# A change to a kernel

A Trainium2 kernel in raw Bass. Each change is traced through the code before it is run; then its result is given, and at the end why.

## The inputs

From the reference program:

~~~python
D_MODEL = 1024
BATCH = 1
SEQ = 512
DEPTH = 1
HEAD_DIM = 64
N_META = 16
BLOCK = 128
NEG_INF = -1e30
SWA_WINDOW = 128
SWA_Q_HEADS = 8
SWA_KV_HEADS = 2
SWA_GROUP = SWA_Q_HEADS // SWA_KV_HEADS
FOX_HEADS = 8
LRU_WIDTH = D_MODEL // 2
LRU_BLOCKS = 8
LRU_BLOCK_DIM = LRU_WIDTH // LRU_BLOCKS
CONV_WIDTH = 4
LRU_C = 8.0
REL_BUCKETS = 32
REL_MAX_DIST = 128
D_FF = ((-(-8 * D_MODEL // 3)) + 255) // 256 * 256
N_BRANCH = 3
SPLIT_SIZES = (
    SWA_Q_HEADS * HEAD_DIM,
    SWA_KV_HEADS * HEAD_DIM,
    SWA_KV_HEADS * HEAD_DIM,
    FOX_HEADS * HEAD_DIM,
    FOX_HEADS * HEAD_DIM,
    FOX_HEADS * HEAD_DIM,
    FOX_HEADS,
    LRU_WIDTH,
    LRU_WIDTH,
    N_BRANCH * D_MODEL,
)
IN_COLS = sum(SPLIT_SIZES)
M_HEADS = 4
M_HEAD_DIM = 128
M_WIDTH = M_HEADS * M_HEAD_DIM
CHUNK = 64
D_HEADS = 4
D_HEAD_DIM = 64
D_V_DIM = 2 * D_HEAD_DIM
D_WIDTH = D_HEADS * D_V_DIM
ROPE_THETA = 500000.0
ROPE_DIM = D_HEAD_DIM // 4
Q_BLOCK = 128
N_GROUPS = 4
TOP_K = 2
EPS = 1e-6
def setup_inputs(seed=0):
    out = dict(first_inputs(seed))
    for name, value in second_inputs(seed + 1).items():
        if name != "x":
            out[name + "_2"] = value
    return out
def setup_inputs(seed=0):
    import zlib
    import numpy as np
    out = dict(_drawn_inputs(seed))
    spreads = {}
    factors = {'norm_mix': 3.549,
     'swa_sinks': 64.0,
     'lru_b_r': 8.0,
     'lru_b_i': 8.0,
     'norm1_w_2': 4.739,
     'b_igate_2': 193.353,
     'conv_b_2': 52.608,
     'mlstm_norm_w_2': 18.208,
     'q_norm_w_2': 7.626,
     'k_norm_w_2': 8.0,
     'lam_q1_2': 50.616,
     'lam_k1_2': 50.544,
     'lam_q2_2': 8.0,
     'lam_k2_2': 6.194,
     'subln_w_2': 16.701,
     'b_rg_2': 20.962,
     'b_re_2': 26.088,
     'norm2_w_2': 4.766}
    for name, (base, spread) in spreads.items():
        noise = np.random.default_rng([zlib.crc32(name.encode()), seed]).standard_normal(out[name].shape)
        drawn = base * np.exp(spread * noise) if base else spread * noise
        out[name] = __import__('jax').numpy.asarray(drawn.astype(out[name].dtype))
    for name, factor in factors.items():
        out[name] = (out[name] * factor).astype(out[name].dtype)
    return out
~~~

## The kernel

This version passes the check below. Parts that the changes do not touch are left out, as marked.

~~~python
from contextlib import ExitStack
import numpy as np
import concourse.bass as bass
from concourse import mybir
F32 = mybir.dt.float32
F32R = mybir.dt.float32r
BF16 = mybir.dt.bfloat16
I32 = mybir.dt.int32
U32 = mybir.dt.uint32
ALU = mybir.AluOpType
ACT = mybir.ActivationFunctionType
AX_X = mybir.AxisListType.X
P = 128
D = 1024
KC = D // P
S = 512
M = 16
T = S + M
NB = S // P
DH = 64
W1 = 512
C1 = W1 // P
# ... lines 23 to 25 left out
EPS = 1e-6
SLAB = 2048
RAW, HL, ARAW = 3, 2, 2
BAND = 2 * P
SKEW = 3 * P
NE = 32
NG = 4
EPG = NE // NG
DE = 256
LOST = -1e30
CAP = P // 2
NOV = (2 * S - 1) // (CAP + 1)
BASE = NE // 2 + 1
NPAIR = BASE + NOV - 2
# ... lines 40 to 78 left out
    at, col = 0, {}
    for rows, start in ((ROWS_A, 0), (ROWS_B, P)):
        at = start
# ... lines 82 to 89 left out
    def __call__(self, ins, k=1):
# ... lines 91 to 98 left out
    def slab(name, kind, outs, banks=4):
# ... lines 100 to 111 left out
        slabs.append(dict(name=name, kind=kind, outs=gs, n=n))
# ... lines 113 to 129 left out
        for half in range(2):
# ... lines 131 to 133 left out
    for half in range(2):
        for q in range(2):
            slab(("gate", 2, half, q), "W", feat(("gate", 2), 4 * half + 2 * q, 2, False), 2)
    for half in range(2):
# ... lines 138 to 142 left out
        for _ in range(n):
# ... lines 144 to 161 left out
        for half in range(2):
# ... lines 163 to 166 left out
    for half in range(2):
# ... lines 168 to 171 left out
SLABS, GROUPS, BANK = plan_dense()
SLAB_OF = {s["name"]: s for s in SLABS}
# ... lines 174 to 203 left out
def softmax_units(kind, tiles):
    units = []
    for pair in range(4):
        for i in range(NB):
# ... lines 208 to 212 left out
            for lo, hi in zip(cuts, cuts[1:]):
                for side in range(2):
# ... lines 215 to 220 left out
                        bias = tiles["bias"][:, h, 0:own]
                    else:
# ... lines 223 to 226 left out
                        bias = tiles["bias"][:, h, BAND - (own - first):BAND]
                    keys = tiles["k"][half, pair, first:own] if kind == "fox" else tiles["k"][half, first:own]
                    units.append(dict(kind=kind, pair=pair, side=side, i=i, h=h, q=tiles["q"][half, pair, P * i:P * i + P],
                                      k=keys[:, lo:hi], L=hi - lo,
                                      mask=(own - P - lo) if kind == "fox" and hi == own - first else None,
                                      bias=bias[:, lo:hi], start=lo == 0, end=hi == own - first,
                                      values=[(o - lo, v) for o, v in values if lo <= o < hi]))
    return units
def shared_events():
    mean = dict(ms=1, root=1, rms=1)
    norm = dict(squared=KC, summed=KC, bc=1, **mean)
    split = dict(normed=KC, hi=KC, lo=KC)
# ... lines 239 to 245 stand in the diff
    out = {}
    for family, stages in families:
        before = {}
# ... lines 249 to 252 left out
    for chain, events in CHAINS.items():
# ... lines 254 to 258 left out
CHAINS = dict(
# ... lines 260 to 278 stand in the diff
    ctx = ExitStack()
    with ctx:
        sems, shared = {}, dict(SHARED)
        def S_(name):
            name = shared.get(name, (name, 0))[0]
            if name not in sems:
                sems[name] = ctx.enter_context(nc.semaphore(name))
            return sems[name]
        def when(name, value):
            return S_(name), shared.get(name, (name, 0))[1] + value
        base = (nc.sbuf_base + 63) // 64 * 64
        KB = 1024
        def at(name, kb, shape, dt=F32):
            return nc.alloc_sbuf_tensor_at(name, [P] + list(shape), dt, offset=int(base + kb * KB))[:]
        cst = at("cst", 0, [CTOT])
        pcol = at("pcol", 5.5, [2 * P])
        ones = at("ones", 6.5, [P])
        small = at("small", 7.0, [256])
# ... lines 297 to 303 left out
        rb = at("rb", 9.0, [36])
        stat = at("stat", 9.25, [64])
        hT = at("hT", 10, [KC, S])
# ... lines 307 to 312 left out
        W0 = 99
# ... lines 314 to 338 left out
        merged = at("merged", Z0 + 26.75, [KC, S])
# ... lines 340 to 370 left out
        dP = at("dP", W0 + 60, [2, 2, S])
# ... lines 372 to 406 stand in the diff
        r8 = at("r8", R0 + 10.25, [16, 2, NB])
        later = at("later", R0 + 10.75, [NE])
# ... lines 409 to 411 left out
        gh = at("gh", R0 + 11.0625, [NB, NG])
        eover = at("eover", R0 + 11.125, [NOV + 1], I32)
# ... lines 414 to 421 stand in the diff
        def K(name, w=None):
            return cst[:, CO[name]:CO[name] + (w or CW[name])]
        ident = K("ident")
        wsq = small[:, 208:224].rearrange("p (n j) -> p n j", j=2)
        ada_acc = [K("dist_mask", 256), K("onehot", 256)]
        vfm = [K("dist_mask", 256), K("onehot", 256)]
# ... lines 428 to 433 stand in the diff
            name = s["name"]
# ... lines 435 to 506 left out
        def freed(eng, g):
            b, used = BANK[g]
            eng.wait_ge(*when(f"bank_free{b}", used + 1))
        def merged_at(eng, tag, it):
            if it < KC:
                freed(eng, (("branch" if tag == "m1" else "branch2", 0), it))
# ... lines 513 to 518 stand in the diff
        N_FOX, N_PARTS = len(fox), len(parts)
# ... lines 520 to 591 left out
        def load_expert(sp, t, half, e):
            load_gate_up(sp, t, half, e)
            load_down(sp, t, half, e)
# ... lines 595 to 603 left out
        choice_gap, choice_exp, weight1, weight2 = (r4[:, n, :] for n in (0, 1, 2, 3))
# ... lines 605 to 608 left out
        def _(sp):
# ... lines 610 to 615 left out
            for s in SLABS:
# ... lines 617 to 630 left out
                if s["name"] == ("kf", 1):
                    sp.wait_ge(*when("stage_ready", 8))
                    sp.dma_start(skew.rearrange("(p n) -> p n", p=P), stage.rearrange("p h n -> p (h n)")
                                 ).then_inc(S_("skew_written"), 16)
                if s["name"] == ("branch2", 1, 0):
                    sp.wait_ge(*when("dn_summed", C1))
                    load_expert(sp, 0, 0, 0)
# ... lines 638 to 659 stand in the diff
            with sp.If(more_tiles(sp)):
# ... lines 661 to 663 left out
                for n in range(2):
                    sp.wait_ge(*when(f"y_stored{n}", 16 * len(range(n, NPAIR, 2))))
# ... lines 666 to 675 left out
        def _(pool):
# ... lines 677 to 685 left out
            for g, w in enumerate(("lru_w_r", "lru_w_i")):
                for j in range(2):
                    pool.dma_start(bd[DH * j:DH * j + DH, g, :, DH * j:DH * j + DH],
                                   a[w][0].rearrange("(c j) i o -> j i c o", j=2)[j]).then_inc(S_("bd_landed"), 16)
# ... lines 690 to 692 left out
                                    pattern=[[1, P]], channel_multiplier=-1).then_inc(S_("pool_set"), 1)
# ... lines 694 to 699 stand in the diff
# ... lines 700 to 705 left out
            def scatter(t):
                pool.wait_ge(*when("y_even", t + 1))
                pool.wait_ge(*when("y_odd", t + 1))
# ... lines 709 to 714 stand in the diff
            gather(1)
            for t in range(BASE):
# ... lines 717 to 727 left out
        def _(act):
            chain = Count(S_("act_chain"))
            def link(ins):
                chain(ins)
                act.wait_ge(chain.sem, chain.n)
# ... lines 733 to 987 left out
            def evacuate(s, gs):
                k = s["name"][0]
                for g in gs:
# ... lines 991 to 1004 left out
                    elif k == "gate2":
                        b, c = g[0][1], g[1]
# ... lines 1007 to 1012 stand in the diff
# ... lines 1013 to 1042 left out
                    elif k == "qf":
                        act.wait_ge(*when("skew_written", 16))
# ... lines 1045 to 1050 stand in the diff
                if name in LRU_AFTER:
                    lru_gates(LRU_AFTER.index(name))
                if k == "ffu":
                    for c in (2 * name[1], 2 * name[1] + 1):
                        freed(act, ("ffu", c))
                        nc.scalar.activation(FH[:, c, :], ftmp[:, c % 2, :], ACT.Copy).then_inc(S_("f_hi"), 1)
                if k in ("wo", "wo2"):
                    tag = "n_ffn" if k == "wo" else "n_two"
                    for c in (2 * name[1], 2 * name[1] + 1):
                        freed(act, (k, c))
                        if k == "wo2" and c >= 4:
# ... lines 1062 to 1067 stand in the diff
                        c = 2 * name[1] + c + (C1 if k == "km" else 0)
# ... lines 1069 to 1078 left out
            for s in W_SLABS:
# ... lines 1080 to 1103 left out
                elif not any(f[0][0]["h"] <= s["h"] <= f[-1][0]["h"] for f in (MIX_FLOW, FLOW2)):
                    begin(s)
# ... lines 1106 to 1135 stand in the diff
                    act.wait_ge(*when("y_done", t - 1))
                nc.scalar.activation(AT[:, t % 2, :], bank(2, 2 * P), ACT.Copy).then_inc(S_("at_ready"), 1)
# ... lines 1138 to 1164 left out
        def _(dve):
            V = nc.vector
            chain = Count(S_("dve_chain"))
            def link(ins):
                chain(ins)
                dve.wait_ge(chain.sem, chain.n)
# ... lines 1171 to 1271 left out
            def norm_apply(tag, src, gcols, split, out_name=None, shift=None, dst=None):
                dve.wait_ge(*when(tag + "_summed", KC))
                V.tensor_scalar(stat[:, 40:44], bank(4, 4), 1.0 / D, EPS, ALU.mult, ALU.add).then_inc(S_(tag + "_ms"), 1)
                inverse(tag, stat[:, 44:48])
                dve.wait_ge(*when(tag + "_bc", 1))
                for n in range(KC):
                    if split:
                        if n >= 2:
                            dve.wait_ge(*when(tag + "_lo", n - 1))
                        V.scalar_tensor_tensor(nout[:, n % 2, :], src[:, n, :], gcols[:, n:n + 1], bank(5), ALU.mult, ALU.mult
                                               ).then_inc(S_(tag + "_normed"), 1)
                        m = n - 1
                        if m >= 0:
                            norm_lo(tag, m, shift)
                    elif shift is not None:
                        link(V.scalar_tensor_tensor(dst[:, n, :], src[:, n, :], gcols[:, n:n + 1], bank(5), ALU.mult, ALU.mult))
                        V.tensor_scalar(dst[:, n, :], dst[:, n, :], shift[:, n:n + 1], None, ALU.add).then_inc(S_(out_name), 1)
                    else:
                        V.scalar_tensor_tensor(dst[:, n, :], src[:, n, :], gcols[:, n:n + 1], bank(5), ALU.mult, ALU.mult
                                               ).then_inc(S_(out_name), 1)
                if split:
                    norm_lo(tag, KC - 1, shift)
# ... lines 1294 to 1375 left out
                V.tensor_tensor(qkm[:, 0, h, :], bank(4), d, ALU.mult).then_inc(S_("ml_h"), 1)
# ... lines 1377 to 1529 left out
            def ada_sums(s):
# ... lines 1531 to 1536 left out
                for c in range(1, KC):
                    ins = V.scalar_tensor_tensor(acc, w[:, c, :], col("c_2", c), acc, ALU.mult, ALU.add)
                    if c < KC - 1:
# ... lines 1540 to 1545 stand in the diff
                dve.wait_ge(*when("mod_ready", 1))
# ... lines 1547 to 1559 left out
            def begin(s, split=True):
# ... lines 1561 to 1570 left out
                if name == ("ffo", 0):
# ... lines 1572 to 1578 stand in the diff
                if name == ("gate", 0, 0, 0):
# ... lines 1580 to 1587 left out
                if name == ("wo2", 0):
                    for n in range(KC):
# ... lines 1590 to 1595 stand in the diff
            def evacuate(s, gs):
                k = s["name"][0]
                for g in gs:
# ... lines 1599 to 1609 left out
                    elif k == "branch2":
# ... lines 1611 to 1614 left out
                        dst = tile if b else merged2(c)
# ... lines 1616 to 1620 left out
                    elif k in ("wo", "wo2", "ffo"):
                        src = ready(g)
                        n = g[1]
                        if k == "wo2":
                            ins = V.scalar_tensor_tensor(hT[:, n, :], src, gate1[:, n:n + 1], hT[:, n, :], ALU.mult, ALU.add)
# ... lines 1626 to 1631 stand in the diff
                        gg = ("ffg", c)
                        dve.wait_ge(*when(f"bank_free{BANK[gg][0]}", BANK[gg][1] + 1))
                        V.tensor_tensor(ftmp[:, c % 2, :], ftmp[:, c % 2, :], src, ALU.mult).then_inc(S_(f"bank_free{BANK[g][0]}"), 1)
# ... lines 1635 to 1658 left out
            def end(s):
# ... lines 1660 to 1688 left out
                if name == ("if", 0):
# ... lines 1690 to 1695 stand in the diff
                if s["kind"] == "A":
# ... lines 1697 to 1729 left out
                elif not any(f[0][0]["h"] <= s["h"] <= f[-1][0]["h"] for f in FLOWS):
# ... lines 1731 to 1750 stand in the diff
                link(V.tensor_tensor(cand, x, peak.unsqueeze(2).to_broadcast(w), ALU.is_ge))
# ... lines 1752 to 1757 left out
            V.tensor_tensor(gd, gl, gmax.unsqueeze(2).to_broadcast([P, NB, NG]), ALU.subtract).then_inc(S_("group_gap"), 1)
# ... lines 1759 to 1767 left out
            V.tensor_tensor(choice_gap, m2_, m1_, ALU.subtract).then_inc(S_("choice_gap"), 1)
            V.tensor_tensor(both, ohs[:, 0], ohs[:, 1], ALU.add).then_inc(S_("choices"), 1)
# ... lines 1770 to 1815 left out
            link(V.tensor_tensor(ovm, K("expert", NOV).unsqueeze(2).to_broadcast([P, NOV, NE]),
                                 incl.unsqueeze(1).to_broadcast([P, NOV, NE]), ALU.is_ge))
# ... lines 1818 to 1821 left out
            V.tensor_copy(eover[:, 0:NOV], ends).then_inc(S_("overflow_ready"), 1)
# ... lines 1823 to 1825 left out
            V.scalar_tensor_tensor(tok, found, -1.0, gaps, ALU.add, ALU.add).then_inc(S_("tokens_ready"), 1)
            dve.wait_ge(*when("group_exp", 1))
            dve.wait_ge(*when("choice_exp", 1))
            link(V.tensor_reduce(pg, ge, AX_X, ALU.add))
            link(V.tensor_scalar(weight2, choice_exp, 1.0, None, ALU.add))
# ... lines 1831 to 1846 stand in the diff
            def y_copy(t):
# ... lines 1848 to 1850 left out
                V.tensor_copy(Yt[:, t % 2, 512:], bank(5)).then_inc(S_("y_odd"), 1)
# ... lines 1852 to 1861 left out
            dve.wait_ge(*when("g2_even", 1))
            dve.wait_ge(*when("g2_odd", 1))
            for t in range(NB):
                y = yg[:, t, 0:D]
# ... lines 1866 to 1872 stand in the diff
            MM = nc.tensor.matmul
            def take(g):
                b, used = BANK[g]
                if used:
                    pe.wait_ge(*when(f"bank_free{b}", used))
# ... lines 1878 to 1882 left out
            def pieces(s):
# ... lines 1884 to 1935 left out
            def head_sums(tag, src):
                for n in range(C1):
# ... lines 1938 to 1940 left out
                    ins.then_inc(S_(tag + "_summed"), 1)
            def head_spread(tag, b):
                pe.wait_ge(*when(tag + "_rms", 1))
                for c in range(C1):
                    for t in range(NB):
# ... lines 1946 to 1966 stand in the diff
                    ins = MM(bank(6, 1, 2 * i + j), ada_acc[i % 2][:, P * j:P * j + P], ones[:, 0:1], start=True, stop=True)
# ... lines 1968 to 1979 left out
            def ml_spread(h):
# ... lines 1981 to 1985 left out
# ... lines 1986 to 1993 stand in the diff
# ... lines 1994 to 2116 left out
            def mix_piece(at_):
# ... lines 2118 to 2147 left out
                if at_ in t_at:
# ... lines 2149 to 2153 left out
                    for m in (n, n + 1):
                        for j, (lo, v) in enumerate(parts[m]["values"]):
                            ins = nc.tensor.transpose(bank(5 + m % 2, P, P * j), Sb[:, m % 4, lo:lo + P], ident)
# ... lines 2157 to 2167 stand in the diff
            pe.wait_ge(*when("rows_landed", 16 * len(ROWS_A)))
            nc.tensor.transpose(bank(7, na), rowsA[0:na], ident[0:na, 0:na]).then_inc(S_("col_mm"), 1)
# ... lines 2170 to 2243 left out
            def end(s):
                name = s["name"]
# ... lines 2246 to 2255 stand in the diff
                if name == ("xc", 0):
                    pe.wait_ge(*when("params", PARAMS))
                    nc.tensor.transpose(bank(5, nb), rowsB[0:nb], ident[0:nb, 0:nb]).then_inc(S_("col_b_mm"), 1)
# ... lines 2259 to 2275 left out
            for s in SLABS:
# ... lines 2277 to 2313 left out
                elif s["name"][0] == "ffo":
                    begin(s)
# ... lines 2316 to 2370 stand in the diff
            def transpose_act(t):
# ... lines 2372 to 2376 left out
                ins.then_inc(S_("ta_done"), 1)
# ... lines 2378 to 2385 stand in the diff
                    for half in halves(t):
# ... lines 2387 to 2429 left out
~~~

## The check

Each version is built for the chip and then run in the instruction-level simulator with its race detector on. The run must end, and the outputs must be finite and agree with the reference within bounds. A version can fail by a data race, a semaphore race, a deadlock, NaN or inf, wrong values, a read of memory that it has not written, or a refusal by the build. The simulator fills memory that was never written with NaN and refuses most reads of bytes that still belong to an earlier tile.

## Change 1, to the kernel above

~~~diff
--- before.py
+++ after.py
@@ -239,7 +239,7 @@
     families = [
         ("norm", [("n_ffn", dict(norm, **split)), ("n_fin", norm), ("n_one", dict(bc=1, **mean, **split)),
                   ("mn", dict(squared=C1, summed=C1, bc=C1, **mean)),
-                  ("dn", dict(squared=C1, summed=C1, bc=C1, **mean)), ("n_two", norm)]),
+                  ("dn", dict(squared=C1, summed=C1, bc=C1, **mean)), ("n_two", dict(squared=KC, summed=KC, **mean))]),
         ("merge", [("m1", dict(oh=3 * C1, ol=3 * C1, merged=2 * KC, hi=KC, lo=KC)),
                    ("m2", dict(oh=2, ol=2, merged=KC, hi=KC, lo=KC))]),
     ]
@@ -260,19 +260,19 @@
     act_steps=[("rms1", 2), ("identb_ready", 1), ("xt_copied", 8), ("umh_ready", 1), ("lam_exp", 1), ("forget_ln", 1),
                ("lru_tanh", 4), ("lru_sqrt", 4), ("cum_copied", 8), ("f_hi", FC), ("lam_exps", 1),
                ("if_ln", 1), ("if_g4", 1), ("if_ready", 1), ("sincos", 2), ("ml_absden", 4), ("df_out", 4),
-               ("logits_copied", 1), ("h2t_copied", 8), ("choice_exp", 1), ("xtm_even", 4), ("g2_even", 1), ("y1_scaled", 4)],
+               ("xtm_copied", 8), ("h2t_copied", 4), ("choice_exp", 1), ("g2_even", 1), ("y1_scaled", 4)],
     dve_steps=[("xs_ready", 5), ("cols", 1), ("ul_ready", 8), ("um_ready", 1), ("uml_ready", 1),
                ("lam_abs", 1), ("lru_cols", 1), ("cols_b", 1), ("stage_ready", 8), ("conv_ready", 4), ("cum_ready", 2), ("lru_psum_read", 4), ("lru_scanned", 4), ("lru_done", 4),
                ("ada_summed", 24), ("mod_ready", 1), ("lam_prod", 2), ("h_final", 8), ("if_cum", 1),
                ("if_guard", 1), ("if_negm", 1), ("angles", 1), ("ml_h", 4), ("ml_gated", 4), ("qk_roped", 8), ("df_normed", 4),
-               ("h2_ready", 8), ("group_gap", 1), ("choice_gap", 1), ("choices", 1), ("spots_ready", 1),
-               ("overflow_ready", 1), ("tokens_ready", 1), ("choice_weights", 1), ("xtm_odd", 4), ("g2_odd", 1), ("out_ready", 4)],
+               ("router_scaled", 1), ("group_gap", 1), ("choice_gap", 1), ("choices", 1), ("spots_ready", 1),
+               ("overflow_ready", 1), ("tokens_ready", 1), ("choice_weights", 1), ("g2_odd", 1), ("out_ready", 4)],
     pe_steps=[("col_mm", 1), ("us_ready", 8), ("um_mm", 1), ("col_b_mm", 1), ("dist_mm", 8),
               ("lru_mm", 4), ("cum_rows", 8), ("ada_used", 24),
-              ("ffo_used", 10), ("lam_sums", 2), ("if_g", 1), ("if_cols", 1), ("qk_swap", 8), ("router_mm", 1), ("logits_ready", 1),
-              ("h2_major", 8), ("spots_used", 1), ("x_major", 8), ("g2_mm", 1)],
-    sp_moves=[("skew_written", 16), ("sbias_landed", 128), ("h2_stored", 64), ("out_stored", 64)],
-    pool_moves=[("bd_landed", 64), ("pos_landed", 16)],
+              ("ffo_used", 10), ("lam_sums", 2), ("if_g", 1), ("if_cols", 1), ("qk_swap", 8), ("router_mm", 1),
+              ("x_major", 8), ("g2_mm", 1), ("spots_used", 1)],
+    sp_moves=[("skew_written", 16), ("sbias_landed", 128), ("out_stored", 64)],
+    pool_moves=[("bd_landed", 64), ("pos_landed", 16), ("gs_written", 32), ("gs_landed", 32)],
 )
 SHARED = shared_events()
 def build_program(nc, a, out):
@@ -372,35 +372,35 @@
         dPT = at("dPT", W0 + 68, [2, S])
         hsqd = at("hsqd", W0 + 74, [C1, S])
         gsig2 = [at(f"gsig2{n}", W0 + 92.8125 + 8 * n, [4, S]) for n in range(2)]
+        gsT = at("gsT", W0 + 102, [2 * P])
         merged2a = at("merged2a", W0, [4, S])
         merged2b = at("merged2b", W0 + 40, [4, S])
         OH2 = at("OH2", W0 + 8, [C1, S], F32R)
         OL2 = at("OL2", W0 + 16, [C1, S], F32R)
         sq2 = at("sq2", W0, [4, S])
-        WE = [at(f"WE{n}", kb, [KC * 2 * DE + 2 * D]) for n, kb in enumerate((159.8125, 183.8125, 111.8125, 135.8125, 59, 83))]
+        WE = [at(f"WE{n}", kb, [KC * 2 * DE + 2 * D]) for n, kb in enumerate((159.8125, 183.8125, 135.8125, 35, 59, 83))]
         XT = at("XT", 10, [2, KC * P])
         sA = at("sA", 18, [2, DE])
         AT = at("AT", 20, [2, 2 * P])
         g2row = at("g2row", 22, [D])
-        h2t = at("h2t", 26, [NB, D])
         Xg = at("Xg", 26, [2, D])
-        Yt = at("Yt", 34, [2, D])
-        xtm = at("xtm", 42, [NB, D])
-        iota = at("iota", 58, [P])
-        H2 = at("H2", 83, [KC, S])
+        xtm = at("xtm", 111.8125, [NB, D])
+        h2t = at("h2t", 127.8125, [2, D])
+        Yt = at("Yt", 127.8125, [2, D])
+        iota = at("iota", 110.8125, [P])
         yg = at("yg", 159.8125, [NB, 2 * D])
+        T0 = 26
         R0 = 99
-        lgT = at("lgT", R0, [S])
-        lg = at("lg", R0 + 2, [NB, NG + NE])
-        em = at("em", R0 + 2.75, [NB, NE])
-        cnd = at("cnd", R0 + 3.25, [NB, NE])
-        ohs = at("ohs", R0 + 3.75, [2, NB, NE])
-        both = at("both", R0 + 4.75, [NB, NE])
-        inrow = at("inrow", R0, [2 * NB, P])
-        inpair = at("inpair", R0 + 4, [2 * NB, 2, NPAIR])
-        prod = at("prod", R0 + 6, [2, NB, NE])
-        steps7 = at("steps7", R0 + 7, [NE, 7])
-        ovm = at("ovm", R0 + 6, [NOV, NE])
+        lg = at("lg", T0 + 2, [NB, NG + NE])
+        em = at("em", T0 + 2.75, [NB, NE])
+        cnd = at("cnd", T0 + 3.25, [NB, NE])
+        ohs = at("ohs", T0 + 3.75, [2, NB, NE])
+        both = at("both", T0 + 4.75, [NB, NE])
+        inrow = at("inrow", T0, [2 * NB, P])
+        inpair = at("inpair", T0 + 4, [2 * NB, 2, NPAIR])
+        prod = at("prod", T0 + 6, [2, NB, NE])
+        steps7 = at("steps7", T0 + 7, [NE, 7])
+        ovm = at("ovm", T0 + 6, [NOV, NE])
         wr = at("wr", R0 + 8, [KC, NG + NE])
         eN = at("eN", R0 + 9.25, [4, NE])
         r4 = at("r4", R0 + 9.75, [32, NB])
@@ -414,8 +414,8 @@
         tok = at("tok", R0 + 11.25, [2, NPAIR], U32)
         thr = at("thr", R0 + 11.5, [2, 7])
         places = at("places", R0 + 11.5625, [2, NE])
-        ids = at("ids", 58.5, [2 * NB, 2])
-        gaps = at("gaps", 58.625, [2, NPAIR])
+        ids = at("ids", 111.3125, [2 * NB, 2])
+        gaps = at("gaps", 111.375, [2, NPAIR])
         psum = ctx.enter_context(nc.psum_tensor("psum", [P, 8 * 512], F32))[:]
         def bank(b, n=512, at_=0):
             return psum[:, 512 * b + at_:512 * b + at_ + n]
@@ -428,6 +428,7 @@
         def col(name, c=0, n=1):
             return pcol[:, COL[name] + c:COL[name] + c + n]
         h2_dram = nc.dram_tensor("h2_rows", (S, D), F32, kind="Internal").ap()
+        gs_dram = nc.dram_tensor("gain_shift", (2, D), F32, kind="Internal").ap()
         y_dram = nc.dram_tensor("choice_rows", (2 * S, D), F32, kind="Internal").ap()
         skew = nc.dram_tensor("skew", (P * 8 * SKEW,), F32, kind="Internal").ap()
         def slab_dmas(s, dst):
@@ -513,6 +514,7 @@
             else:
                 eng.wait_ge(*when(tag + "_merged", it - KC + 1))
         gain = small[:, 72:80]
+        gain8, shift8 = small[:, 228:236], small[:, 236:244]
         shift1, scale1, gate1, shift2, scale2, gate2 = (mod[:, 8 * i:8 * i + 8] for i in range(6))
         fox = softmax_units("fox", dict(q=QO[:, 1], k=kf, v=vf, vm=vfm, bias=cbias))
         parts = fox + softmax_units("swa", dict(q=QO[:, 0], k=ka, v=va, vm=vam, bias=sbias))
@@ -638,22 +640,19 @@
                 if s["name"] == ("wo2", 2):
                     sp.wait_ge(*when("m2_lo", KC))
                     load_expert(sp, 0, 1, NE // 2)
+                if s["name"] == ("wo2", 3):
                     load_expert(sp, 1, 0, 1)
-                if s["name"] == ("wo2", 3):
-                    load_expert(sp, 1, 1, NE // 2 + 1)
                 if s["name"] == ("qf", 0):
                     sp.wait_ge(*when("skew_written", 16))
                     lines = skew[P - 1:P - 1 + P * (8 * SKEW - 1)].rearrange("(p n) -> p n", p=P)
                     for h in range(8):
                         sp.dma_start(sbias[:, h, :], lines[:, SKEW * h:SKEW * h + BAND]).then_inc(S_("sbias_landed"), 16)
             sp.wait_ge(*when("dense_ready", len(GROUPS)))
+            load_expert(sp, 1, 1, NE // 2 + 1)
             load_expert(sp, 2, 0, 2)
-            for t in range(NB):
-                sp.wait_ge(*when("h2t_copied", 2 * t + 2))
-                sp.dma_start(h2_dram[P * t:P * t + P, :], h2t[:, t, :]).then_inc(S_("h2_stored"), 16)
-            sp.wait_ge(*when("spots_used", 1))
+            sp.wait_ge(*when("n_two_summed", KC))
+            load_expert(sp, 2, 1, NE // 2 + 2)
             sp.wait_ge(*when("overflow_ready", 1))
-            load_expert(sp, 2, 1, NE // 2 + 2)
             for t in range(3, BASE - 1):
                 load_pair(sp, t, (t, t + NE // 2))
             load_pair(sp, BASE - 1, [sp.value_load(eover[0:1, x:x + 1], min_val=0, max_val=NE - 1) for x in range(2)])
@@ -694,6 +693,12 @@
             for n in range(KC):
                 freed(pool, ("ffo", n))
             pool.dma_start(posi, a["positions_2"][0].partition_broadcast(P)).then_inc(S_("pos_landed"), 16)
+            pool.wait_ge(*when("gs_rows", 1))
+            for n in range(2):
+                pool.dma_start(gs_dram[n].rearrange("(c p) -> c p", p=P), gsT[0:KC, P * n:P * n + P]).then_inc(S_("gs_written"), 16)
+            pool.wait_ge(*when("gs_written", 32))
+            for n, x in enumerate((gain8, shift8)):
+                pool.dma_start(x, gs_dram[n].rearrange("(p k) -> p k", p=P)).then_inc(S_("gs_landed"), 16)
             pool.wait_ge(*when("m2_lo", KC))
             for w, c0, n in ((a["w_rg_2"], 0, NG), (a["w_re_2"], NG, NE)):
                 pool.dma_start(wr[:, :, c0:c0 + n], w[0].rearrange("(k p) n -> p k n", p=P)).then_inc(S_("router_landed"), 16)
@@ -709,6 +714,9 @@
                 pool.indirect_dma_start(out=y_dram, out_offset=bass.IndirectOffsetOnAxis(ap=tok[:, 1, t:t + 1], axis=0),
                                         in_=Yt[:, t % 2, :], in_offset=None,
                                         bounds_check=2 * S - 1, oob_is_err=False).then_inc(S_(f"y_stored{t % 2}"), 16)
+            for t in range(NB):
+                pool.wait_ge(*when("h2t_copied", t + 1))
+                pool.dma_start(h2_dram[P * t:P * t + P, :], h2t[:, t % 2, :]).then_inc(S_("h2_stored"), 16)
             pool.wait_ge(*when("h2_stored", 16 * NB))
             pool.wait_ge(*when("tokens_ready", 1))
             gather(0)
@@ -1007,6 +1015,8 @@
                         src = ready(g)
                         if b:
                             merged_at(act, "m2", c)
+                        elif c >= 4:
+                            act.wait_ge(*when("gs_written", 32))
                         copy_out(g, gsig2[c // 4][:, c % 4, :], src, scale=0.5, func=ACT.Tanh)
                     elif k == "ffg":
                         c = g[1]
@@ -1045,6 +1055,10 @@
                         copy_out(g, QO[:, 1, g[1], :], ready(g), scale=-DH ** -0.5)
                     elif k == "qa":
                         copy_out(g, QO[:, 0, g[1], :], ready(g), scale=-DH ** -0.5)
+            def rows_copy(c):
+                act.wait_ge(*when("x_major", c + 1))
+                nc.scalar.activation(xtm[:, :, P * c:P * c + P], bank(6 + c % 2).rearrange("p (t n) -> p t n", t=NB), ACT.Copy
+                                     ).then_inc(S_("xtm_copied"), 1)
             def end(s):
                 name = s["name"]
                 k = name[0]
@@ -1062,6 +1076,8 @@
                             act.wait_ge(*when("n_two_summed", c - 3))
                         sq = merged[:, c, :] if k == "wo" else sq2[:, c % 4, :]
                         nc.scalar.activation(sq, hT[:, c, :], ACT.Square).then_inc(S_(tag + "_squared"), 1)
+                        if k == "wo2" and c:
+                            rows_copy(c - 1)
                 if k in ("qm", "km"):
                     for c in range(2):
                         freed(act, (k, 2 * name[1] + c))
@@ -1106,30 +1122,32 @@
                     evacuate(s, s["outs"])
                     end(s)
             root("n_two", stat[:, 44:48], stat[:, 40:44])
-            act.wait_ge(*when("router_mm", 1))
-            nc.scalar.activation(lgT[0:NG + NE, :], bank(6)[0:NG + NE], ACT.Copy).then_inc(S_("logits_copied"), 1)
-            def h2_copy(v):
-                act.wait_ge(*when("h2_major", v + 1))
-                nc.scalar.activation(h2t[:, v // 2, 512 * (v % 2):512 * (v % 2) + 512], bank(v % 4), ACT.Copy
+            rows_copy(KC - 1)
+            act.wait_ge(*when("xtm_copied", KC))
+            act.wait_ge(*when("n_two_rms", 1))
+            def h2_copy(t):
+                if t >= 2:
+                    act.wait_ge(*when("h2_stored", 16 * (t - 1)))
+                nc.scalar.activation(h2t[:, t % 2, :], xtm[:, t, :], ACT.Copy, scale=stat[:, 48 + t:49 + t]
                                      ).then_inc(S_("h2t_copied"), 1)
-            for v in range(NB):
-                h2_copy(v)
+            h2_copy(0)
+            h2_copy(1)
             act.wait_ge(*when("group_gap", 1))
             nc.scalar.activation(ge, gd, ACT.Exp).then_inc(S_("group_exp"), 1)
-            for v in range(NB, 2 * NB):
-                h2_copy(v)
+            h2_copy(2)
+            h2_copy(3)
             act.wait_ge(*when("choice_gap", 1))
             nc.scalar.activation(choice_exp, choice_gap, ACT.Exp).then_inc(S_("choice_exp"), 1)
-            for t in range(NB):
-                act.wait_ge(*when("x_major", 2 * t + 1))
-                nc.scalar.activation(xtm[:, t, 0:512], bank(2 * t % 4), ACT.Copy).then_inc(S_("xtm_even"), 1)
             act.wait_ge(*when("g2_mm", 1))
-            nc.scalar.activation(g2row[:, 0:512], bank(4), ACT.Copy).then_inc(S_("g2_even"), 1)
+            nc.scalar.activation(g2row[:, 0:512], bank(2), ACT.Copy).then_inc(S_("g2_even"), 1)
+            act.wait_ge(*when("gs_landed", 32))
             def xt_copy(t):
                 if t >= 2:
                     act.wait_ge(*when("gu_done", t - 1))
                 act.wait_ge(*when("tx_done", t + 1))
-                nc.scalar.activation(XT[:, t % 2, 0:512], bank(0), ACT.Copy).then_inc(S_("xt_even"), 1)
+                for k in range(4):
+                    nc.scalar.activation(XT[:, t % 2, P * k:P * k + P], bank(0, P, P * k), ACT.Identity, scale=gain8[:, k:k + 1],
+                                         bias=shift8[:, k:k + 1]).then_inc(S_("xt_even"), 1)
             def act_copy(t):
                 act.wait_ge(*when("ta_done", t + 1))
                 if t >= 2:
@@ -1540,6 +1558,22 @@
                         link(ins)
                 ins.then_inc(S_("ada_summed"), 1)
             summed = []
+            def routing_numbers():
+                link(V.tensor_scalar(later, K("expert"), -1000.0, None, ALU.add))
+                link(V.tensor_tensor_scan(iota, ones, ones, -1.0, ALU.mult, ALU.add))
+                link(V.tensor_scalar(thr[:, 0, :], iota[:, 1:8], float(CAP), 0.5, ALU.mult, ALU.add))
+                link(V.tensor_scalar(thr[:, 1, :], thr[:, 0, :], -1.0, None, ALU.add))
+                link(V.tensor_scalar(places[:, 0, :], K("expert"), NE // 2 - 0.5, float(CAP), ALU.is_ge, ALU.mult))
+                link(V.scalar_tensor_tensor(places[:, 1, :], places[:, 0, :], -0.5 * NE / CAP, K("expert"), ALU.mult, ALU.add))
+                for c in range(2):
+                    V.tensor_scalar(ids[:, NB * c:NB * c + NB, 0], K("token"), 1.0, None, ALU.add).then_inc(S_("dve_chain"), 1)
+                    V.tensor_scalar(ids[:, NB * c:NB * c + NB, 1], K("token"), 2.0, c + 1.0, ALU.mult, ALU.add).then_inc(S_("dve_chain"), 1)
+                    chain.n += 2
+            def router_scale():
+                dve.wait_ge(*when("router_shift", 1))
+                link(V.tensor_tensor(rb, bank(7, NG + NE), rb, ALU.add))
+                dve.wait_ge(*when("router_landed", 32))
+                V.tensor_tensor(wr, wr, gain.unsqueeze(2).to_broadcast([P, KC, NG + NE]), ALU.mult).then_inc(S_("router_scaled"), 1)
             def modulation():
                 dve.wait_ge(*when("ada_used", 24))
                 V.tensor_tensor(mod, bank(6, 48), col("b_ada_2", 0, 48), ALU.add).then_inc(S_("mod_ready"), 1)
@@ -1572,7 +1606,7 @@
                     modulation()
                 if name == ("if", 0):
                     two_norms()
-                    link(V.scalar_tensor_tensor(gain, scale2, 1.0, col("norm2_w_2", 0, 8), ALU.add, ALU.mult))
+                    V.scalar_tensor_tensor(gain, scale2, 1.0, col("norm2_w_2", 0, 8), ALU.add, ALU.mult).then_inc(S_("gain_two"), 1)
                     dve.wait_ge(*when("lam_exps", 1))
                     link(V.tensor_tensor(nlam, small[:, 71:72], small[:, 70:71], ALU.subtract))
                     link(V.tensor_scalar(nlam, nlam, -0.2, None, ALU.add))
@@ -1590,6 +1624,7 @@
                         dve.wait_ge(*when("m2_hi", n + 1))
                         V.scalar_tensor_tensor(AL[:, n, :], merged2(n), 0.5, AH[:, n, :].bitcast(F32), ALU.mult, ALU.subtract
                                                ).then_inc(S_("m2_lo"), 1)
+                    routing_numbers()
                 if name == ("qf", 1):
                     for c in range(C1):
                         lru_scan(c)
@@ -1626,6 +1661,8 @@
                         else:
                             ins = V.tensor_tensor(hT[:, n, :], src, hT[:, n, :], ALU.add)
                         ins.then_inc(S_(f"bank_free{BANK[g][0]}"), 1)
+                        if g == ("wo2", 0):
+                            router_scale()
                     elif k == "ffu":
                         c = g[1]
                         src = ready(g)
@@ -1690,6 +1727,9 @@
                     gates_rows()
                 if name == ("qm", 0):
                     gates_maximum()
+                if name == ("km", 0):
+                    dve.wait_ge(*when("gs_turned", 1))
+                    V.tensor_copy(gsT[0:KC, :], bank(7, 2 * P)[0:KC]).then_inc(S_("gs_rows"), 1)
                 if name == ("qm", 1):
                     angles()
             for s in SLABS:
@@ -1731,20 +1771,15 @@
                     begin(s)
                     evacuate(s, s["outs"])
                     end(s)
-            norm_apply("n_two", hT, gain, False, out_name="h2_ready", shift=shift2, dst=H2)
-            link(V.tensor_scalar(later, K("expert"), -1000.0, None, ALU.add))
-            link(V.tensor_tensor_scan(iota, ones, ones, -1.0, ALU.mult, ALU.add))
-            link(V.tensor_scalar(thr[:, 0, :], iota[:, 1:8], float(CAP), 0.5, ALU.mult, ALU.add))
-            link(V.tensor_scalar(thr[:, 1, :], thr[:, 0, :], -1.0, None, ALU.add))
-            link(V.tensor_scalar(places[:, 0, :], K("expert"), NE // 2 - 0.5, float(CAP), ALU.is_ge, ALU.mult))
-            link(V.scalar_tensor_tensor(places[:, 1, :], places[:, 0, :], -0.5 * NE / CAP, K("expert"), ALU.mult, ALU.add))
-            for c in range(2):
-                V.tensor_scalar(ids[:, NB * c:NB * c + NB, 0], K("token"), 1.0, None, ALU.add).then_inc(S_("dve_chain"), 1)
-                V.tensor_scalar(ids[:, NB * c:NB * c + NB, 1], K("token"), 2.0, c + 1.0, ALU.mult, ALU.add).then_inc(S_("dve_chain"), 1)
-                chain.n += 2
-            dve.wait_ge(*when("logits_ready", 1))
+            dve.wait_ge(*when("n_two_summed", KC))
+            V.tensor_scalar(stat[:, 40:44], bank(4, 4), 1.0 / D, EPS, ALU.mult, ALU.add).then_inc(S_("n_two_ms"), 1)
+            dve.wait_ge(*when("n_two_root", 1))
+            V.reciprocal(stat[:, 48:52], stat[:, 44:48]).then_inc(S_("n_two_rms"), 1)
+            dve.wait_ge(*when("n_two_rms", 1))
+            dve.wait_ge(*when("router_mm", 1))
             link(V.tensor_tensor(lg, bank(5, NB * (NG + NE)).rearrange("p (t n) -> p t n", t=NB),
-                                 rb.unsqueeze(1).to_broadcast([P, NB, NG + NE]), ALU.add))
+                                 stat[:, 48:52].unsqueeze(2).to_broadcast([P, NB, NG + NE]), ALU.mult))
+            link(V.tensor_tensor(lg, lg, rb.unsqueeze(1).to_broadcast([P, NB, NG + NE]), ALU.add))
             def best(x, idx, peak, found, cand):
                 w = [P] + list(x.shape[1:])
                 link(V.tensor_reduce(peak, x, AX_X, ALU.max))
@@ -1831,16 +1866,16 @@
             link(V.tensor_tensor(pg, pg, weight2, ALU.mult))
             link(V.reciprocal(weight1, pg))
             V.tensor_tensor(weight2, weight1, choice_exp, ALU.mult).then_inc(S_("choice_weights"), 1)
-            for t in range(NB):
-                dve.wait_ge(*when("x_major", 2 * t + 2))
-                V.tensor_copy(xtm[:, t, 512:], bank((2 * t + 1) % 4)).then_inc(S_("xtm_odd"), 1)
             dve.wait_ge(*when("g2_mm", 1))
-            V.tensor_copy(g2row[:, 512:], bank(5)).then_inc(S_("g2_odd"), 1)
+            V.tensor_copy(g2row[:, 512:], bank(3)).then_inc(S_("g2_odd"), 1)
+            dve.wait_ge(*when("gs_landed", 32))
             def xt_copy(t):
                 if t >= 2:
                     dve.wait_ge(*when("gu_done", t - 1))
                 dve.wait_ge(*when("tx_done", t + 1))
-                V.tensor_copy(XT[:, t % 2, 512:], bank(1)).then_inc(S_("xt_odd"), 1)
+                for k in range(4, KC):
+                    V.tensor_scalar(XT[:, t % 2, P * k:P * k + P], bank(1, P, P * (k - 4)), gain8[:, k:k + 1], shift8[:, k:k + 1],
+                                    ALU.mult, ALU.add).then_inc(S_("xt_odd"), 1)
             def gated(t):
                 dve.wait_ge(*when("silu_ready", t + 1))
                 V.tensor_tensor(sA[:, t % 2, :], sA[:, t % 2, :], bank(3, DE, DE), ALU.mult).then_inc(S_("act_ready"), 1)
@@ -1866,7 +1901,7 @@
                 dve.wait_ge(*when("y1_scaled", t + 1))
                 link(V.scalar_tensor_tensor(y, yg[:, t, D:], weight2[:, t:t + 1], y, ALU.mult, ALU.add))
                 link(V.tensor_tensor(y, y, g2row, ALU.mult))
-                dve.wait_ge(*when("xtm_even", t + 1))
+                dve.wait_ge(*when("xtm_copied", KC))
                 V.tensor_tensor(xtm[:, t, :], xtm[:, t, :], y, ALU.add).then_inc(S_("out_ready"), 1)
         @block.tensor
         def _(pe):
@@ -1946,21 +1981,43 @@
                         ins = MM(bank(b + c, P, P * t), rms16[:, NB * c + t:NB * c + t + 1].to_broadcast([P, P]), ident,
                                  start=True, stop=True)
                     ins.then_inc(S_(tag + "_bc"), 1)
-            def norm_sums(tag, n0, n1):
+            def norm_sums(n0, n1):
                 for n in range(n0, n1):
-                    sq = merged[:, n, :] if tag == "n_ffn" else sq2[:, n % 4, :]
-                    pe.wait_ge(*when(tag + "_squared", n + 1))
+                    pe.wait_ge(*when("n_ffn_squared", n + 1))
                     for t in range(NB):
-                        ins = MM(bank(4, 1, t), sq[:, P * t:P * t + P], ones[:, 0:1], start=n == t == 0,
+                        ins = MM(bank(4, 1, t), merged[:, n, P * t:P * t + P], ones[:, 0:1], start=n == t == 0,
                                  stop=n == KC - 1, skip_group_check=True)
-                    ins.then_inc(S_(tag + "_summed"), 1)
+                    ins.then_inc(S_("n_ffn_summed"), 1)
             def norm_pe(tag):
-                norm_sums(tag, KC - 2, KC)
+                norm_sums(KC - 2, KC)
                 pe.wait_ge(*when(tag + "_summed", KC))
                 pe.wait_ge(*when(tag + "_rms", 1))
                 for t in range(NB):
                     ins = MM(bank(5, P, P * t), stat[:, 44 + t:45 + t].to_broadcast([P, P]), ident, start=True, stop=True)
                 ins.then_inc(S_(tag + "_bc"), 1)
+            def router_shift():
+                pe.wait_ge(*when("router_landed", 32))
+                for c in range(KC):
+                    ins = MM(bank(7, NG + NE), shift2[:, c:c + 1].to_broadcast([P, P]), wr[:, c, :], start=c == 0, stop=c == KC - 1)
+                ins.then_inc(S_("router_shift"), 1)
+            def rows_of(c):
+                if c == 0:
+                    pe.wait_ge(*when("router_scaled", 1))
+                pe.wait_ge(*when("n_two_squared", c + 1))
+                for t in range(NB):
+                    ins = MM(bank(4, 1, t), sq2[:, c % 4, P * t:P * t + P], ones[:, 0:1], start=c == t == 0, stop=c == KC - 1,
+                             skip_group_check=True)
+                ins.then_inc(S_("n_two_summed"), 1)
+                for t in range(NB):
+                    ins = MM(bank(5, NG + NE, (NG + NE) * t), hT[:, c, P * t:P * t + P], wr[:, c, :], start=c == t == 0,
+                             stop=c == KC - 1, skip_group_check=True)
+                if c == KC - 1:
+                    ins.then_inc(S_("router_mm"), 1)
+                if c >= 2:
+                    pe.wait_ge(*when("xtm_copied", c - 1))
+                for t in range(NB):
+                    ins = nc.tensor.transpose(bank(6 + c % 2, P, P * t), hT[:, c, P * t:P * t + P], ident)
+                ins.then_inc(S_("x_major"), 1)
             def ada_columns(i):
                 pe.wait_ge(*when("ada_summed", i + 1))
                 for j in range(2):
@@ -1986,8 +2043,7 @@
                 sel = ident[0:4, h:h + 1].to_broadcast([4, P])
                 MM(bank(6), sel, ifr[0:4, 5, :], start=True, stop=True).then_inc(S_("ml_bc"), 1)
             def ml_guard(h):
-                if h:
-                    pe.wait_ge(*when("ml_h", h))
+                pe.wait_ge(*(when("ml_h", h) if h else when("gs_rows", 1)))
                 sel = ident[0:4, h:h + 1].to_broadcast([4, P])
                 MM(bank(7), sel, ifr[0:4, 6, :], start=True, stop=True).then_inc(S_("ml_guard"), 1)
             def ml_scores(n):
@@ -2157,11 +2213,12 @@
                     ins.then_inc(S_("mix_pt"), 1)
             def ranks():
                 pe.wait_ge(*when("choices", 1))
-                for t in range(NB):
-                    for b in range(t + 1):
-                        MM(bank(7, NE, NE * t), K("strict") if b == t else ones, both[:, b, :], start=b == 0, stop=b == t)
-                for b in range(NB):
-                    ins = MM(bank(7, NE, NE * NB), ones, both[:, b, :], start=b == 0, stop=b == NB - 1)
+                pe.wait_ge(*when("xtm_copied", KC))
+                MM(bank(7, NB * NE), K("strict"), both.rearrange("p t n -> p (t n)"), start=True, stop=False, skip_group_check=True)
+                for b in range(1, NB + 1):
+                    n = NE * (NB + 1 - b)
+                    ins = MM(bank(7, n, NE * b), ones, both.rearrange("p t n -> p (t n)")[:, 0:n], start=False, stop=b == NB,
+                             skip_group_check=True)
                 ins.then_inc(S_("rank_mm"), 1)
             na, nb = sum(n for _, n in ROWS_A), sum(n for _, n in ROWS_B)
             pe.wait_ge(*when("cst_landed", 16))
@@ -2246,10 +2303,15 @@
                 k = name[0]
                 if k in ("ffg", "ffu"):
                     columns_of_pending()
-                if k in ("wo", "wo2") and name[1]:
-                    norm_sums("n_ffn" if k == "wo" else "n_two", 2 * name[1] - 2, 2 * name[1])
+                if k == "wo" and name[1]:
+                    norm_sums(2 * name[1] - 2, 2 * name[1])
                 if name == ("qm", 0):
                     gates_rows()
+                if name == ("km", 0):
+                    pe.wait_ge(*when("gain_two", 1))
+                    for n, x in enumerate((gain, shift2)):
+                        ins = nc.tensor.transpose(bank(7, P, P * n)[0:KC], x, ident)
+                    ins.then_inc(S_("gs_turned"), 1)
                 if name == ("qm", 1):
                     pe.wait_ge(*when("h_final", KC))
                     gates_columns()
@@ -2316,55 +2378,39 @@
                     ffn_out(s)
                 elif not any(f[0][0]["h"] <= s["h"] <= f[-1][0]["h"] for f in FLOWS):
                     begin(s)
-                    for _ in pieces(s):
-                        pass
+                    for j, _ in enumerate(pieces(s)):
+                        if s["name"][0] == "wo2":
+                            i = s["name"][1]
+                            if (i, j) == (0, 1):
+                                router_shift()
+                            if (i, j) == (1, 0):
+                                rows_of(0)
+                            if i and j == 1:
+                                rows_of(2 * i - 1)
+                            if i and j == 2:
+                                rows_of(2 * i)
                     end(s)
-            norm_pe("n_two")
-            pe.wait_ge(*when("router_landed", 32))
+            rows_of(KC - 1)
+            for b in (2, 3):
+                pe.wait_ge(*when(f"bank_free{b}", max(BANK[g][1] + 1 for g in GROUPS if BANK[g][0] == b)))
             for c in range(KC):
-                pe.wait_ge(*when("h2_ready", c + 1))
-                ins = MM(bank(6)[0:NG + NE], wr[:, c, :], H2[:, c, :], start=c == 0, stop=c == KC - 1)
-            ins.then_inc(S_("router_mm"), 1)
-            pe.wait_ge(*when("logits_copied", 1))
-            for t in range(NB):
-                ins = nc.tensor.transpose(bank(5, NG + NE, (NG + NE) * t), lgT[0:NG + NE, P * t:P * t + P],
-                                          ident[0:NG + NE, 0:NG + NE])
-            ins.then_inc(S_("logits_ready"), 1)
-            def token_major(v, src, done):
-                t, half = v // 2, v % 2
-                for j in range(4):
-                    ins = nc.tensor.transpose(bank(v % 4, P, P * j), src[:, 4 * half + j, P * t:P * t + P], ident)
-                ins.then_inc(S_(done), 1)
-            for v in range(2 * NB):
-                if v >= 4:
-                    pe.wait_ge(*when("h2t_copied", v - 3))
-                if v == 4:
-                    ranks()
-                token_major(v, H2, "h2_major")
+                ins = MM(bank(2 + c // 4, P, P * (c % 4)), gate2[:, c:c + 1].to_broadcast([P, P]), ident, start=True, stop=True)
+            ins.then_inc(S_("g2_mm"), 1)
+            ranks()
             pe.wait_ge(*when("spots_ready", 1))
-            pe.wait_ge(*when("logits_copied", 1))
             for n in range(2 * NB):
                 ins = MM(bank(6, 2 * NPAIR), inrow[:, n, :], inpair[:, n].rearrange("p c n -> p (c n)"), start=n == 0,
                          stop=n == 2 * NB - 1)
             ins.then_inc(S_("spots_used"), 1)
-            for v in range(2 * NB):
-                if v < 4:
-                    pe.wait_ge(*when("h2t_copied", 5 + v))
-                else:
-                    pe.wait_ge(*when("xtm_odd" if v % 2 else "xtm_even", v // 2 - 1))
-                token_major(v, hT, "x_major")
-            for c in range(KC):
-                ins = MM(bank(4 + c // 4, P, P * (c % 4)), gate2[:, c:c + 1].to_broadcast([P, P]), ident, start=True, stop=True)
-            ins.then_inc(S_("g2_mm"), 1)
-            pe.wait_ge(*when("xtm_even", NB))
-            pe.wait_ge(*when("xtm_odd", NB))
+            for b in range(2):
+                pe.wait_ge(*when(f"bank_free{b}", max(BANK[g][1] + 1 for g in GROUPS if BANK[g][0] == b)))
             pe.wait_ge(*when("g2_even", 1))
             pe.wait_ge(*when("g2_odd", 1))
             def transpose_rows(t):
                 pe.wait_ge(*when(f"xg_landed{t % 2}", 16 * (t // 2 + 1)))
                 if t:
-                    pe.wait_ge(*when("xt_even", t))
-                    pe.wait_ge(*when("xt_odd", t))
+                    pe.wait_ge(*when("xt_even", 4 * t))
+                    pe.wait_ge(*when("xt_odd", 4 * t))
                 for j in range(KC):
                     ins = nc.tensor.transpose(bank(j // 4, P, P * (j % 4)), Xg[:, t % 2, j::KC], ident)
                 ins.then_inc(S_("tx_done"), 1)
@@ -2378,8 +2424,8 @@
             def gate_up(t):
                 for half in halves(t):
                     pe.wait_ge(*when(f"gu_landed{(2 * t + half) % SLOTS}", 32 * loads_before(t, half)))
-                pe.wait_ge(*when("xt_even", t + 1))
-                pe.wait_ge(*when("xt_odd", t + 1))
+                pe.wait_ge(*when("xt_even", 4 * (t + 1)))
+                pe.wait_ge(*when("xt_odd", 4 * (t + 1)))
                 if t:
                     pe.wait_ge(*when("act_ready", t))
                 for k in range(KC):
~~~

### Trace

1. Inventory, in diff order.
 - `n_two` loses `bc`.
 - `act_steps`, `dve_steps` and `pe_steps` are re-listed. `pe_steps` now ends `("router_mm", 1), ("x_major", 8), ("g2_mm", 1), ("spots_used", 1)`.
 - `gsT` is new; `WE`, `xtm`, `h2t`, `Yt`, `iota`, `ids`, `gaps` move, and the routing temporaries go to `T0 = 26`.
 - `gs_dram`, `gain8`, `shift8` are new.
 - SP: expert loads are re-timed and the h2 store leaves. Pool: a gain/shift round trip and the h2 store arrive.
 - ACT: `rows_copy`, a scaled `h2_copy`, affine `xt_copy`.
 - DVE: `routing_numbers`, `router_scale`, `gsT` copy, logits scaled by 1/rms.
 - PE: `router_shift` (bank 7), `rows_of` (banks 4, 5, 6/7), `ranks` as one group, gate rows into banks 2 and 3, waits on banks 0 to 3.

2. Space at `T0`. `NOV` = 1023 // 65 = 15, `BASE` = 17, `NPAIR` = 30. `inrow` covers 26 to 30 KB, `inpair` is 8*2*30*4 = 1920 bytes (30 to 31.875), `prod` 32 to 33, `ovm` 1920 bytes from 32, `steps7` 896 bytes from 33. All end below 34, and `WE[3]` starts at 35. `Xg` covers 26 to 34; `gather(0)` follows `tokens_ready`. The first printed writer, `lg`, comes behind the `router_mm` wait, whose strength is examined in step 6.

3. Upper space. `places` ends at 110.8125, where `iota` starts; `ids` takes 64 bytes from 111.3125, `gaps` 240 bytes from 111.375, ending before `xtm` at 111.8125. `xtm` ends at 127.8125, `h2t` at 135.8125, `WE[2]` at 159.8125. `iota` lies inside `OH2` (107 to 115). `routing_numbers()` follows the loop over `m2_hi`, which the merged branch results feed, so those matmuls have finished. `WE[5]` (83 to 107) covers `sq2` (99 to 107) and its load waits for `n_two_summed` KC. `Yt` shares `h2t`, but gathers wait for `h2_stored` 64 first. These hold.

4. `gsT` is 201 to 202 KB, within `gsig2[1]` (199.8125 to 207.8125). The writer for `c >= 4` waits `gs_written` 32. Earlier tenants of those bytes are in left-out lines. Layout: `gs_dram[n]` stores element 128c+p, and the read `(p k)` gives `gain8[p, k]` = gain of 8p+k. The transpose of `Xg[:, t%2, j::KC]` puts element j+8p on partition p, so `gain8[:, k]` matches. Router algebra: `rb` gains shift times the unscaled `wr`; `wr` is scaled only after `router_shift`. It agrees.

5. PSUM groups. In `rows_of`, banks 4 and 5 each start only at `c == t == 0`; the Trainium skill's PSUM page says such a start clears the bits of the bank, so the other columns overwrite first and add later. Bank 7 passes from `router_shift` to DVE, and `rows_of(0)` waits `router_scaled`. In `ranks`, the strict product covers 128 columns with start; b = 1 adds `ones` times `both[0..3]` at columns 32 to 160, and columns 128 to 160 have clear bits, so they overwrite. Sums at block t are those of all earlier blocks, as before.

6. Do the chain orders match program order? `when(name, value)` returns a shared semaphore and an offset plus value. The offset computation is left out, but names listed in order with counts place each event after the counts before it. Let B be the count before `router_mm`. Then `router_mm` 1 is B+1 and `x_major` v is B+1+v. ACT order is `xtm_copied` x8, `h2t_copied` x4, `choice_exp`, `g2_even`: it matches. DVE order matches too.
 PE does not. `rows_of(0)` ends with `ins.then_inc(S_("x_major"), 1)`, and so do `rows_of(1)` to `rows_of(6)`. Only `if c == KC - 1` increments `router_mm`. Both names resolve to one semaphore, so the values are: after `rows_of(0)` B+1, after `rows_of(1)` B+2, after `rows_of(6)` B+7, at `router_mm` B+8, at the last transposes B+9.

7. Effect on ACT. `rows_copy(c)` waits for B+2+c, met by the transposes of `rows_of(c+1)`. For c = 0 that is `rows_of(1)`, which needs `n_two_squared` 2, issued before the wait. For c = 3, `rows_of(4)` needs `n_two_squared` 5 and `xtm_copied` 3, both already issued. For c = 6, B+8 comes from `router_mm` before PE reaches its `xtm_copied` 7-1 wait. For c = 7, B+9 arrives last. The copies are late but of the right data, and bank 6 is not rewritten by c+2 before the copy since that waits `xtm_copied`. These waits alone form no cycle. Whether the weight splits of the next slab precede the blocked ACT copy is in left-out lines.

8. Effect on DVE. Before the logits it runs `dve.wait_ge(*when("router_mm", 1))`, that is B+1, which `rows_of(0)` already met in slab `("wo2", 1)`. Does another wait cover the last router products? `n_two_summed` KC is incremented by the sum matmuls of `rows_of(7)`, issued before that trip's four matmuls into `bank(5, NG + NE, ...)`. `n_two_root` and `n_two_rms` follow from the sums through ACT and DVE. By its own `router_mm` wait alone, `V.tensor_tensor(lg, bank(5, ...), ...)` has no ordering after the c = 7 writes to bank 5. The Trainium skill's PSUM page wants engines kept apart per bank by a semaphore on the producer. A delay alone is no ordering.

9. Is it a semaphore race instead? All increments on this semaphore come from PE in program order, so each value has one fixed source; the wait is simply met by an earlier one. The access that this wait does not protect is the PSUM read.

10. Remaining places. Banks 2 and 3 wait for their last `bank_free` before the gate rows; banks 0 and 1 likewise before `transpose_rows`. `xt_even` and `xt_odd` give four increments per trip, and waits use `4 * t` and `4 * (t + 1)`. `h2_copy(2)` waits `h2_stored` 16 for slot 0, and `h2_copy(3)` 32. These counts agree.

11. Weighing: the likely fault is the bank 5 read by DVE against the last four router matmuls, because `router_mm` is listed before `x_major` but raised after seven of its increments. A hang through the longer ACT waits is possible only through unseen lines. The forecast is a data race in PSUM.

Verdict before the run: it fails with a data race (chance of passing: 6 in 100).

### Result

The version failed with a semaphore race.

~~~text
SemaphoreRace: Activation (I-2833) waits for semaphore $152 h2_stored >= 16, which can be met by Pool (I-973) (incremented it to 16) and also by Pool (I-975) (incremented it to 32): on hardware the wait may pass after either.
~~~

## Trying a fix

The message says that Activation's wait for `h2_stored` >= 16 may be met by increments of two Pool DMAs, the one that brings it to 16 and the one that brings it to 32. `h2_copy(2)` makes that wait to reuse `h2t` slot 0. The new Pool loop waits only for `h2t_copied` t + 1, so store 1 can be issued while store 0 is in flight, and parts of both can sum to 16. Step 10 checked the counts only. The repair must issue each store after the earlier ones' full counts; a Pool wait does so without another semaphore. `gs_written` follows `pos_landed` on one shared semaphore likewise, so it gets the same guard. The separate `router_mm` wait of steps 6 and 8 is replaced by one for `x_major` KC, raised after the last router products.

~~~diff
--- before.py
+++ after.py
@@ -270,5 +270,5 @@
     pe_steps=[("col_mm", 1), ("us_ready", 8), ("um_mm", 1), ("col_b_mm", 1), ("dist_mm", 8),
               ("lru_mm", 4), ("cum_rows", 8), ("ada_used", 24),
-              ("ffo_used", 10), ("lam_sums", 2), ("if_g", 1), ("if_cols", 1), ("qk_swap", 8), ("router_mm", 1),
+               ("ffo_used", 10), ("lam_sums", 2), ("if_g", 1), ("if_cols", 1), ("qk_swap", 8),
               ("x_major", 8), ("g2_mm", 1), ("spots_used", 1)],
     sp_moves=[("skew_written", 16), ("sbias_landed", 128), ("out_stored", 64)],
@@ -694,4 +694,5 @@
                 freed(pool, ("ffo", n))
             pool.dma_start(posi, a["positions_2"][0].partition_broadcast(P)).then_inc(S_("pos_landed"), 16)
+            pool.wait_ge(*when("pos_landed", 16))
             pool.wait_ge(*when("gs_rows", 1))
             for n in range(2):
@@ -716,4 +717,6 @@
                                         bounds_check=2 * S - 1, oob_is_err=False).then_inc(S_(f"y_stored{t % 2}"), 16)
             for t in range(NB):
+                if t:
+                    pool.wait_ge(*when("h2_stored", 16 * t))
                 pool.wait_ge(*when("h2t_copied", t + 1))
                 pool.dma_start(h2_dram[P * t:P * t + P, :], h2t[:, t % 2, :]).then_inc(S_("h2_stored"), 16)
@@ -1777,5 +1780,5 @@
             V.reciprocal(stat[:, 48:52], stat[:, 44:48]).then_inc(S_("n_two_rms"), 1)
             dve.wait_ge(*when("n_two_rms", 1))
-            dve.wait_ge(*when("router_mm", 1))
+            dve.wait_ge(*when("x_major", KC))
             link(V.tensor_tensor(lg, bank(5, NB * (NG + NE)).rearrange("p (t n) -> p t n", t=NB),
                                  stat[:, 48:52].unsqueeze(2).to_broadcast([P, NB, NG + NE]), ALU.mult))
@@ -2012,6 +2015,4 @@
                     ins = MM(bank(5, NG + NE, (NG + NE) * t), hT[:, c, P * t:P * t + P], wr[:, c, :], start=c == t == 0,
                              stop=c == KC - 1, skip_group_check=True)
-                if c == KC - 1:
-                    ins.then_inc(S_("router_mm"), 1)
                 if c >= 2:
                     pe.wait_ge(*when("xtm_copied", c - 1))
~~~

Store t now starts only after the full 16 * t, so increments beyond 16 or 32 are ordered after the counted ones. ACT fills slots 0 and 1 before its first store wait, and Pool's waits need only its own earlier DMAs, so no cycle arises. The `x_major` wait orders the bank 5 read after all router products, and PE needs nothing that DVE does after it. The remaining risk is another fault in the many moved buffers and left-out lines. Chance of passing: 66 in 100.

The patched version passed the check.

The run confirms that the patched version passes; it was not run on a chip. `16 * t` cures the `h2_stored` race but orders more than needed, giving up the overlap of stores. That each store "must" follow the earlier ones' full counts is too strict: one semaphore per slot of `h2t` would also do, and even on one semaphore store 3 already follows ACT's wait for 32. That `gs_written` is exposed "likewise" is not shown: no message names it, its printed waits ask for both stores, and the `gs_landed` DMAs are issued after such a wait. No run tested the other hunks alone; they rest on left-out offsets. `x_major` KC also waits for the last transposes. "PE needs nothing that DVE does after it" is false beyond that point: `ranks()` waits for `choices`.

## Why change 1 failed

The deciding rule is in the Trainium skill's DMA page: the engines of a DMA finish independently, so two in-flight DMAs on one semaphore can together bring it to 16 with neither fully landed. Both being Pool's orders nothing across those engines: one may finish its shares of both stores while another has not finished its share of store 0. On a chip ACT could overwrite rows that store 0 still reads, putting wrong rows in `h2_dram` (not run). Before the change `h2t` had `NB` slots, and the only printed wait was for the total, `16 * NB`.

The trace in hindsight. Step 10 went wrong: "`h2_copy(2)` waits `h2_stored` 16 for slot 0, and `h2_copy(3)` 32. These counts agree." It checked totals and took 16 to mean store 0. The wait for 32 has the same weakness with store 2, though the message does not name it. Step 9 asked about a semaphore race only for the PE semaphore, whose increments come from in-order matmuls.

Steps 6 to 8 derived the `router_mm` fault from assumed offsets, and step 11 called it likely, although the offset computation was not shown. The printed increments do run against the order in `pe_steps`, but the failing run reported nothing about bank 5. The patched version removes `router_mm` together with the `h2_stored` race, so its pass does not show that the event was faulty. The claimed fault is unsupported: ACT's `rows_copy(6)` waits for B+8, which `router_mm` raises, before `root("n_two")`, and DVE waits for `n_two_root` before it reads bank 5.

To carry over. When a wait on a DMA semaphore asks for less than the total, list the DMAs on that semaphore that it does not count. The increments of each must be ordered after the wait or after the increments that it counts. If they are ordered after neither, they can help to meet the wait, and the count does not show that the awaited DMAs are done.
